# A change to a kernel

A Trainium2 kernel in raw Bass. Each change is traced through the code before it is run; then its result is given, and at the end why.

## The inputs

From the reference program:

~~~python
D_MODEL = 1024
BATCH = 1
SEQ = 1024
DEPTH = 1
DEC_BATCH = 8
DEC_SEQ = 1
PAST_LEN = 8192
PAGE_SIZE = 128
N_META = 16
RMS_EPS = 1e-6
MLA_HEADS = 16
Q_LORA = 384
KV_LORA = 256
NOPE_DIM = 64
ROPE_DIM = 32
V_DIM = D_MODEL // MLA_HEADS
ROPE_THETA = 10000.0
Q_BLOCK = 128
MLA_SCALE = (NOPE_DIM + ROPE_DIM) ** -0.5
NEG_BIG = -1e30
GDN_HEADS = 8
GDN_DK = 128
GDN_DV = D_MODEL // GDN_HEADS
GDN_KEY = GDN_HEADS * GDN_DK
GDN_VAL = GDN_HEADS * GDN_DV
GDN_QKV = 2 * GDN_KEY + GDN_VAL
CONV_W = 4
CHUNK = 64
N_GROUPS = 4
EXPERTS_PER_GROUP = 8
N_EXPERTS = N_GROUPS * EXPERTS_PER_GROUP
TOP_K = 2
D_EXPERT = 256
MOE_BLOCK = 128
OFF_KV = Q_LORA
OFF_QKV = OFF_KV + KV_LORA + ROPE_DIM
OFF_Z = OFF_QKV + GDN_QKV
OFF_B = OFF_Z + GDN_VAL
OFF_A = OFF_B + GDN_HEADS
OFF_GM = OFF_A + GDN_HEADS
OFF_GG = OFF_GM + D_MODEL
D_IN = OFF_GG + D_MODEL
IN_SPLITS = [OFF_KV, OFF_QKV, OFF_Z, OFF_B, OFF_A, OFF_GM, OFF_GG]
kernel_name = 'hybrid_mla_gdn_hmoe_step'
~~~

The reference program's inputs, by name, type and shape:

~~~text
x_prompt: float32 [1, 1024, 1024]
x_sample: float32 [8, 1, 1024]
cache_kv_latent: float32 [1, 640, 128, 256]
cache_k_rope: float32 [1, 640, 128, 32]
page_table: int32 [8, 64]
state_conv: float32 [1, 8, 3, 3072]
state_gdn: float32 [1, 8, 8, 128, 128]
meta_tokens: float32 [16, 1024]
norm_mix: float32 [1, 1024]
w_in: float32 [1, 1024, 6832]
q_norm: float32 [1, 384]
w_uq: float32 [1, 384, 16, 96]
kv_norm: float32 [1, 256]
w_uk: float32 [1, 256, 16, 64]
w_uv: float32 [1, 256, 16, 64]
conv_w: float32 [1, 4, 3072]
a_log: float32 [1, 8]
dt_bias: float32 [1, 8]
gdn_norm: float32 [1, 128]
w_out: float32 [1, 1024, 1024]
norm_ffn: float32 [1, 1024]
w_group: float32 [1, 1024, 4]
b_group: float32 [1, 4]
w_router: float32 [1, 1024, 32]
b_router: float32 [1, 32]
w_gate: float32 [1, 32, 1024, 256]
w_up: float32 [1, 32, 1024, 256]
w_down: float32 [1, 32, 256, 1024]
norm_final: float32 [1024]
~~~

## The kernel

This version passes the check below. Parts that the changes do not touch are left out, as marked.

~~~python
from contextlib import ExitStack
import concourse.bass as bass
from concourse import mybir
F32 = mybir.dt.float32
I32 = mybir.dt.int32
F32R = mybir.dt.float32r
BF16 = mybir.dt.bfloat16
ALU = mybir.AluOpType
ACT = mybir.ActivationFunctionType
AX_X = mybir.AxisListType.X
P = 128
D = 1024
KD = D // P
NS = 8
META = 16
SEQ = 1024
PROMPT = META + SEQ
ROWS = NS + PROMPT
HEAD_ROWS = NS + META
NT = 1 + SEQ // P
TILES = [(0, HEAD_ROWS)] + [(HEAD_ROWS + P * i, P) for i in range(NT - 1)]
CHUNKS = [(NS, META)] + TILES[1:]
EPS = 1e-6
HEADS = 16
QL = 384
KQ = QL // P
CL = 256
NOPE = 64
ROPE = 32
HALF = ROPE // 2
QK = NOPE + ROPE
# ... lines 32 to 44 left out
EXPERTS = GROUPS * PER_GROUP
DE = 256
BLOCKS = (2 * ROWS + EXPERTS * (P - 1) + P - 1) // P
SLOTS = BLOCKS * P
BANK = 512
# ... lines 50 to 64 left out
    def sb(self, name, shape, dt=F32):
        return self.stack.enter_context(self.nc.sbuf_tensor(name, shape, dt))
    def ps(self, name, shape):
        return self.stack.enter_context(self.nc.psum_tensor(name, shape, F32))
    def sem(self, name):
        self.sems.append(self.nc.alloc_semaphore(name=name))
        return self.sems[-1]
# ... lines 72 to 77 left out
def chained(eng, sem):
    count = [0]
    def link(ins):
        count[0] += 1
        ins.then_inc(sem, 1)
        eng.wait_ge(sem, count[0])
# ... lines 84 to 88 left out
        last = nc.tensor.matmul(out, lhs[a], rhs[b], start=(start and i == 0), stop=(stop and i == 2))
    return last
def load_constants(k):
# ... lines 92 to 98 left out
    with k.scope() as s:
        rows = s.sb("vec_rows", [P, P])
# ... lines 101 to 103 left out
        with nc.Block() as block:
            @block.sync
            def _(sp):
# ... lines 107 to 109 left out
                sp.dma_start(rows[V_CONV:V_MIX, :], d["conv_w"].rearrange("a w (j p) -> (a w j) p", p=P)).then_inc(c_loaded, 16)
                sp.dma_start(rows[V_MIX:V_Q, :], d["norm_mix"].rearrange("a (j p) -> (a j) p", p=P)).then_inc(c_loaded, 16)
                sp.dma_start(rows[V_Q:V_GDN, :], d["q_norm"].rearrange("a (j p) -> (a j) p", p=P)).then_inc(c_loaded, 16)
                sp.dma_start(rows[V_GDN:V_GDN + 1, :], d["gdn_norm"]).then_inc(c_loaded, 16)
            @block.vector
            def _(dve):
# ... lines 116 to 118 left out
                nc.vector.memset(rows[:], 0.0).then_inc(c_zero, 1)
# ... lines 120 to 122 left out
            def _(pe):
                pe.wait_ge(c_loaded, 6 * 16)
                nc.tensor.transpose(turned[:], rows[:], k.ident[:]).then_inc(c_turned, 1)
def normalise_input(k):
    nc, d = k.nc, k.dram
    with k.scope() as s:
# ... lines 129 to 135 left out
        zeroed, masked, hi_kept, lo_made = (s.sem(f"na_{n}") for n in ("zeroed", "masked", "hi_kept", "lo_made"))
        squared, meaned, inverted, rooted, scaled, turn_done, kept = (s.sem(f"na_{n}") for n in (
            "squared", "meaned", "inverted", "rooted", "scaled", "turned", "kept"))
        with nc.Block() as block:
            @block.sync
            def _(sp):
                for t, (r0, n) in enumerate(TILES):
# ... lines 143 to 145 left out
                    if t == 0:
                        sp.dma_start(x[0:NS, 0, :], d["x_sample"].rearrange("b t d -> (b t) d")).then_inc(loaded[0], 16)
                        sp.dma_start(x[NS:HEAD_ROWS, 0, :], d["meta_tokens"]).then_inc(loaded[0], 16)
# ... lines 149 to 151 left out
            def _(pool):
                nc.gpsimd.memset(k.qd[:, 0, :], 0.0)
                nc.gpsimd.memset(k.kvd[:, 0, :], 0.0).then_inc(zeroed, 1)
            @block.scalar
            def _(act):
# ... lines 157 to 160 left out
                def keep_hi(t):
                    r0, n = TILES[t]
                    act.wait_ge(masked, t + 1)
                    nc.scalar.copy(k.hT_hi[:, :, r0:r0 + n], m[:, :, 0:n]).then_inc(hi_kept, 1)
# ... lines 165 to 175 left out
            def _(dve):
# ... lines 177 to 189 left out
                for t, (r0, n) in enumerate(TILES):
                    dve.wait_ge(squared, t + 1)
                    nc.vector.tensor_scalar(mean[0:n, t:t + 1], ss[0:n, t:t + 1], 1.0 / D, EPS,
                                            ALU.mult, ALU.add).then_inc(meaned, 1)
# ... lines 194 to 213 left out
def project_input(k):
    nc, d = k.nc, k.dram
    w_in = d["w_in"][0].rearrange("(c p) n -> p c n", p=P)
    projT = d["projT"].rearrange("(g c) p t -> g p c t", c=4)
    with k.scope() as s:
# ... lines 219 to 229 stand in the diff
                (OFF_BA, 2 * GH, [(r0, n, t) for t, (r0, n) in enumerate(CHUNKS)] + [(0, NS, NT)],
                 lambda n, t: k.ba[0:n, t, :])]
        token_units = sum(len(j[2]) for j in jobs)
        assert token_units % 2 == 0
        J = len(jobs)
        runs = [(OFF_QKV, 0, 2, ACT.Copy), (OFF_QKV + 2 * BANK, 2, 4, ACT.Copy), (OFF_QKV + 6 * BANK, 6, 2, ACT.Silu), (OFF_G, 8, 4, ACT.Sigmoid)]
        with nc.Block() as block:
            @block.sync
            def _(sp):
                def load(before, c0, n, first):
                    for x in range(4):
                        if not first or x >= 2:
                            sp.wait_ge(w_split, before * 4 + (x - 1))
                        sp.dma_start(piece[:, x % 2, :, 0:n], w_in[:, 2 * x:2 * x + 2, bass.ds(c0, n)]).then_inc(piece_loaded[x % 2], 16)
                for i, (c0, n, tiles, _) in enumerate(jobs):
                    load(i, c0, n, i == 0)
                for c0, g0, ng, _ in runs:
                    with sp.Fori(0, ng // 2) as i:
# ... lines 248 to 250 left out
            def _(pe):
# ... lines 252 to 262 left out
                for _, g0, ng, _ in runs:
                    with pe.Fori(0, ng // 2) as i:
                        for h in range(2):
                            slot = (J + h) % 2
# ... lines 267 to 276 left out
            def _(dve):
                def split_weights(slot, n, before):
                    for x in range(4):
# ... lines 280 to 286 left out
                        nc.vector.tensor_tensor(w_lo[:, slot, 2 * x:2 * x + 2, 0:n], mine, m[:, :, 0:n], ALU.subtract).then_inc(w_split, 1)
# ... lines 288 to 291 left out
                for _, g0, ng, _ in runs:
                    with dve.Fori(0, ng // 2) as i:
                        for h in range(2):
                            dve.wait_ge(acc_ready, i * 8 + (token_units + 4 * (g0 + h - 1)))
                            split_weights((J + h) % 2, BANK, i * 2 + (J + g0 + h))
            @block.scalar
            def _(act):
                unit = 0
                for i, (c0, n, tiles, to) in enumerate(jobs):
                    for r0, m, t in tiles:
                        act.wait_ge(acc_ready, unit + 1)
                        nc.scalar.activation(to(m, t), acc[0:m, unit % 2, 0, 0:n], ACT.Copy).then_inc(acc_kept, 1)
                        unit += 1
                for _, g0, ng, func in runs:
                    with act.Fori(0, ng // 2) as i:
                        for h in range(2):
                            if g0:
                                act.wait_ge(stored[h], i * 16 + 16 * (g0 // 2))
                            for c4 in range(4):
                                u = 4 * (g0 + h) + c4
                                act.wait_ge(acc_ready, i * 8 + (token_units + u + 1))
                                for b, (a0, a1) in enumerate(SPANS):
                                    last = nc.scalar.activation(out[:, h, c4, a0:a1], acc[:, u % 2, b, 0:a1 - a0], func)
# ... lines 315 to 323 stand in the diff
                            pool.wait_ge(acc_kept, i * 8 + (token_units + 4 * (g0 + h) + 4))
                            pool.dma_start(projT[bass.ds(i * 2 + (g0 + h), 1)].rearrange("g p c t -> p (g c) t"),
                                           out[:, h]).then_inc(stored[h], 16)
# ... lines 327 to 332 stand in the diff
        state_rows = s.sb("cv_state_rows", [3 * NS, 3 * D])
        stateT = s.sb("cv_stateT", [P, GC, 3 * NS])
        x = s.sb("cv_x", [P, 4, ROWS])
        y = s.sb("cv_y", [P, 4, ROWS])
        tail = s.sb("cv_tail", [NS, 3 * D])
        tail_p = s.sb("cv_tail_p", [3, 3 * D])
        norm = s.sb("cv_norm", [P, 4, ROWS])
        tail_ps = s.ps("cv_tail_ps", [NS, 2, BANK])
        sum_ps = s.ps("cv_sum_ps", [P, 2, 3, BANK])
# ... lines 342 to 354 left out
        with nc.Block() as block:
# ... lines 356 to 369 left out
            def _(dve):
# ... lines 371 to 380 left out
                for j in range(GC):
# ... lines 382 to 386 left out
                    for i in range(3):
# ... lines 388 to 391 left out
                        nc.vector.scalar_tensor_tensor(out=yj[:, 0:NS], in0=earlier(j, 2 - i), scalar=w(j, 2 - i),
                                                       in1=yj[:, 0:NS], op0=ALU.mult, op1=ALU.add).then_inc(
# ... lines 394 to 421 left out
            def _(pe):
# ... lines 423 to 438 left out
                for j in range(GC):
# ... lines 440 to 443 left out
                    nc.tensor.transpose(tail_ps[0:3, j % 2, P:2 * P], x[:, j % 4, ROWS - 3:], k.ident[:]).then_inc(tail_turned, 1)
                    if j in BATCH:
                        sums(BATCH[j])
def gdn_gates(k):
    nc, d = k.nc, k.dram
    NB = NT + 1
    with k.scope() as s:
# ... lines 451 to 456 left out
        loaded, step, acted = s.sem("gg_loaded"), s.sem("gg_step"), s.sem("gg_acted")
        sums = s.sem("gg_sums")
        sums_kept, diffed = s.sem("gg_sums_kept"), s.sem("gg_diffed")
        with nc.Block() as block:
# ... lines 461 to 494 left out
            def _(pe):
# ... lines 496 to 499 left out
                nc.tensor.matmul(t_ps[:, 0, :], k.ones[0:META, :], k.g[0:META, 0, :], start=True, stop=True).then_inc(sums, 1)
def gdn_prompt(k):
    nc, d = k.nc, k.dram
    with k.scope() as s:
        levels = s.sb("gp_levels", [P, 7, P])
        S = s.sb("gp_state", [P, GH, DK])
# ... lines 506 to 509 left out
        consts, zeroed = s.sem("gp_consts"), s.sem("gp_zeroed")
# ... lines 511 to 527 left out
        with nc.Block() as block:
# ... lines 529 to 541 left out
            def _(pe):
# ... lines 543 to 547 left out
                for c in range(NT):
# ... lines 549 to 581 left out
                    for l in range(1, LV[c]):
# ... lines 583 to 598 left out
                        if l == 2:
# ... lines 600 to 602 left out
                            else:
                                pe.wait_ge(zeroed, 1)
# ... lines 605 to 625 left out
            def _(dve):
                nc.vector.memset(S[:], 0.0).then_inc(zeroed, 1)
                dve.wait_ge(consts, 16)
                for c in range(NT):
# ... lines 630 to 647 left out
                    nc.vector.tensor_tensor(ktok[0:n], ps[0][0:n], k.left[0:n, c, :].unsqueeze(2).to_broadcast([n, GH, P]), ALU.mult).then_inc(ktok_kept, 1)
# ... lines 649 to 655 left out
                    for l in range(1, LV[c]):
# ... lines 657 to 663 left out
                        if l == 2:
# ... lines 665 to 668 left out
                            nc.vector.tensor_tensor(r[0:n], r[0:n], k.beta[0:n, c, :].unsqueeze(2).to_broadcast([n, GH, P]), ALU.mult).then_inc(r_ready, 1)
# ... lines 670 to 672 left out
                    nc.vector.tensor_tensor(S[:], decayed[:], ps[2][:], ALU.add).then_inc(S_ready, 1)
            @block.gpsimd
            def _(pool):
                pool.wait_ge(consts, 16)
                pool.wait_ge(zeroed, 1)
                for c in range(NT):
                    sl, n = cols(c)
                    pool.wait_ge(local, 4 * c + 4)
                    for l in range(LV[c]):
# ... lines 682 to 686 left out
                        nc.gpsimd.tensor_tensor(B[0:n, :, 0:n], LT[0:n, :, 0:n],
                                                levels[0:n, l, 0:n].unsqueeze(1).to_broadcast([n, GH, n]), ALU.mult).then_inc(masked, 1)
                        if l == 1:
                            pool.wait_ge(exps, 2 * c + 1)
                            for i, to in ((GH, kg), (0, qg)):
                                nc.gpsimd.tensor_tensor(to[:, :, 0:n], k.convT[:, i:i + GH, sl], row_exp[:, :, 0:n], ALU.mult).then_inc(scaled_k, 1)
                        if l == 2:
                            if c:
                                pool.wait_ge(S_ready, c)
                            nc.gpsimd.tensor_tensor(decayed[:], S[:], k.total_exp[:, c, :].unsqueeze(2).to_broadcast([P, GH, DK]), ALU.mult).then_inc(S_decayed, 1)
# ... lines 697 to 718 left out
def gdn_sample(k):
# ... lines 720 to 722 left out
    with k.scope() as s:
        S = k.sample_state
# ... lines 725 to 734 left out
        rows = s.ps("gs_rows", [pairs, 2, P])
        upd = s.ps("gs_upd", [P, 2, 4, P])
        loaded, stored = s.sem("gs_loaded"), s.sem("gs_stored")
        pe_step, step, scaled, owned, updated, added = (s.sem(f"gs_{n}") for n in ("pe_step", "step", "scaled", "owned", "updated", "added"))
        with nc.Block() as block:
# ... lines 740 to 749 left out
            def _(pe):
# ... lines 751 to 753 left out
                nc.tensor.transpose(rows[:, 0, :], kq[:, 0], k.ident[:]).then_inc(pe_step, 1)
# ... lines 755 to 759 left out
                nc.tensor.transpose(rows[:, 1, :], delta[:], k.ident[:]).then_inc(pe_step, 1)
# ... lines 761 to 766 left out
            def _(pool):
                pool.wait_ge(step, 2)
                pool.wait_ge(pe_step, 2)
                for h in range(GH):
                    nc.gpsimd.tensor_tensor(S[:, :, h, :], S[:, :, h, :], gb[:, 0, h, :].unsqueeze(2).to_broadcast([P, NS, DK]), ALU.mult).then_inc(scaled, 1)
            @block.vector
            def _(dve):
# ... lines 774 to 792 left out
                V.tensor_tensor(oT[:], qs[:], t[:], ALU.add).then_inc(step, 1)
                dve.wait_ge(pe_step, 3)
                V.tensor_copy(drow[:], rows[:, 1, :]).then_inc(step, 1)
                dve.wait_ge(step, 7)
                def pick(g):
                    if g >= 2:
                        dve.wait_ge(updated, g - 1)
                    V.tensor_tensor(own[:, g % 2], drow[:].unsqueeze(1).to_broadcast([pairs, 4, P]),
                                    k.ident[0:pairs, 4 * g:4 * g + 4].unsqueeze(2).to_broadcast([pairs, 4, P]), ALU.mult).then_inc(owned, 1)
                pick(0)
                for g in range(N4):
# ... lines 804 to 809 left out
                    V.tensor_tensor(mine, mine, upd[:, g % 2], ALU.add).then_inc(added, 1)
# ... lines 811 to 816 left out
        squared, summed, logged, rooted, step, done = (s.sem(f"ge_{n}") for n in ("squared", "summed", "logged", "rooted", "step", "done"))
# ... lines 818 to 875 left out
def mla_latents(k):
    nc, d = k.nc, k.dram
    with k.scope() as s:
# ... lines 879 to 886 left out
        loaded, step, acted, turn_done, turn_kept = (s.sem(f"ml_{n}") for n in ("loaded", "step", "acted", "turned", "kept"))
        stored = s.sem("ml_stored")
        with nc.Block() as block:
            @block.sync
            def _(sp):
# ... lines 892 to 896 left out
                for c in range(KQ):
                    sp.dma_start(k.wuq[:, c, :, 0:QK], d["w_uq"][0, c * P:(c + 1) * P]).then_inc(k.w_loaded, 16)
                sp.dma_start(k.wuk[:], d["w_uk"][0].rearrange("(c p) h n -> p c (h n)", p=P)).then_inc(k.w_loaded, 16)
                sp.dma_start(k.turns_of[NOPE:P, :], d["c_ropeT"]).then_inc(k.w_loaded, 16)
                sp.wait_ge(step, 7)
                lat, ro = kvd[:, :, 0:CL], pad[:, :, NOPE:QK]
                for name, src, w in (("latent", lat, CL), ("rope", ro, ROPE)):
                    op, os = d[f"new_{name}_prompt"][0, 0], d[f"new_{name}_sample"][0, :, 0, :]
                    sp.dma_start(os, src[0:NS, 0, :]).then_inc(stored, 16)
                    sp.dma_start(op[0:META], src[NS:HEAD_ROWS, 0, :]).then_inc(stored, 16)
                    sp.dma_start(op[META:].rearrange("(t p) c -> p t c", p=P), src[:, 1:, :]).then_inc(stored, 16)
                sp.wait_ge(stored, 16 * 6)
            @block.vector
            def _(dve):
# ... lines 911 to 915 left out
                cos, sin = rope[:, :, 0:HALF], rope[:, :, HALF:ROPE]
# ... lines 917 to 932 left out
                for t, (r0, n) in enumerate(TILES):
# ... lines 934 to 937 left out
                    nc.vector.tensor_tensor(k.qlT[:, :, r0:r0 + n], bank[:, 1, 0:KQ * P].rearrange("p (c r) -> p c r", c=KQ)[:, :, 0:n],
                                            k.vecT[:, V_Q:V_GDN].unsqueeze(2).to_broadcast([P, KQ, n]), ALU.mult).then_inc(turn_kept, 1)
            @block.scalar
            def _(act):
                act.wait_ge(step, 1)
                act.wait_ge(loaded, 64)
                at = 0
                for t, (r0, n) in enumerate(TILES):
                    for i, (src, w) in enumerate(((kvd, CL), (qd, QL))):
                        if at:
                            act.wait_ge(acted, at)
# ... lines 949 to 953 left out
            def _(pe):
                pe.wait_ge(step, 7)
                for t, (r0, n) in enumerate(TILES):
# ... lines 957 to 961 left out
                    nc.tensor.transpose(bank[0:QK, 0, 2 * P:2 * P + n], pad[0:n, t, :], eye)
                    for c in range(KQ):
                        last = nc.tensor.transpose(bank[:, 1, c * P:c * P + n], qd[0:n, t, c * P:(c + 1) * P], eye)
                    last.then_inc(turn_done, 1)
def attend_prompt(k):
    nc, d = k.nc, k.dram
    PAIRS = HEADS // 2
    PER = 2 * NT
# ... lines 970 to 999 stand in the diff
            hp, i = divmod(u, PER)
            t, a = divmod(i, 2)
            n = CHUNKS[t][1]
            kl = META + P * t
            base = 0 if a == 0 else 3 * BANK - max(0, kl - 2 * BANK)
            return hp, t, a, n, kl, base
# ... lines 1006 to 1011 left out
        def keys(j):
            return (0, META) if j == 0 else (META + P * (j - 1), P)
        def pieces(a, b):
            while a < b:
                e = min(b, (a // BANK + 1) * BANK)
                yield a, e
                a = e
# ... lines 1019 to 1026 stand in the diff
                def load(hp):
                    sp.dma_start(gm[:, hp % 2, NS:], d["projT"][GM0 + hp, :, NS:]).then_inc(pair_loaded[hp % 2], 16)
                    sp.dma_start(mix[:, hp % 2, NS:], d["mixT"][hp, :, NS:]).then_inc(pair_loaded[hp % 2], 16)
                sp.dma_start(future32[:], d["c_future"]).then_inc(loaded, 16)
                load(0)
                load(1)
                for hp in range(PAIRS):
                    sp.wait_ge(mixed, NT * (hp + 1))
                    sp.dma_start(d["mixT"][hp, :, NS:], mix[:, hp % 2, NS:]).then_inc(pair_stored[hp % 2], 16)
                    if hp + 2 < PAIRS:
                        sp.wait_ge(pair_stored[hp % 2], 16 * (hp // 2 + 1))
                        load(hp + 2)
                for i in range(2):
                    sp.wait_ge(pair_stored[i], 16 * PAIRS // 2)
            @block.gpsimd
# ... lines 1042 to 1060 stand in the diff
                    mixes[0] += 1
                    pool.wait_ge(gated, w + 1)
                    pool.wait_ge(roped, turns[0])
                    mine = mix[:, hp % 2, r0:r0 + n]
                    nc.gpsimd.tensor_tensor(mine, mine, og[:, w % 2, 0:n], ALU.add).then_inc(mixed, 1)
                for i in range(4):
# ... lines 1067 to 1077 stand in the diff
                    if u >= 5 and u % 2 == 1:
                        mix_in((u - 5) // 2)
# ... lines 1080 to 1102 stand in the diff
                                nc.tensor.matmul(mid[:, a * HEAD_ROWS:(a + 1) * HEAD_ROWS], k.wuq[:, c, 2 * hp + a, :], k.qlT[:, c, 0:HEAD_ROWS],
                                                 start=(c == 0), stop=(c == KQ - 1))
                        for c in range(2):
                            last = nc.tensor.matmul(mid[:, 2 * HEAD_ROWS:2 * HEAD_ROWS + META], k.wuk[:, c, hp * P:(hp + 1) * P], k.latT[:, c, NS:HEAD_ROWS],
                                                    start=(c == 0), stop=(c == 1))
                    last.then_inc(mid_made, 1)
                def make_values(j):
# ... lines 1110 to 1113 left out
                    for b in range(2):
                        for c in range(2):
                            last = nc.tensor.matmul(sc[0:n, 3 * (j % 2) + b, :], k.latT[:, c, r0:r0 + n], k.wuv[:, c, b * BANK:(b + 1) * BANK],
                                                    start=(c == 0), stop=(c == 1))
                    last.then_inc(v_made, 1)
                def scores(u, middle):
                    hp, t, a, n, kl, base = shape(u)
                    r0, slot = CHUNKS[t][0], 2 * (hp % 2) + a
# ... lines 1122 to 1128 stand in the diff
                            last = nc.tensor.matmul(scf[0:n, x:e], eye[0:n, 0:n], future[0:n, x - m0:e - m0], start=False, stop=True, skip_group_check=True)
                    return last
                def has_middle(u):
                    return shape(u)[4] > 2 * BANK
# ... lines 1133 to 1142 left out
                def values(w):
                    hp, t = divmod(w, NT)
# ... lines 1145 to 1148 left out
                    for j in range(t + 1):
                        kn = keys(j)[1]
                        for a in range(2):
                            h = 2 * hp + a
                            last = nc.tensor.matmul(op[a * NOPE:(a + 1) * NOPE, 0:n], val[0:kn, j, h * NOPE:(h + 1) * NOPE],
# ... lines 1154 to 1157 left out
                for j in range(NT):
                    make_values(j)
                    if j < STEPS:
# ... lines 1161 to 1164 left out
                pe.wait_ge(eyes, 1)
                for u in range(U + 3):
                    if 2 <= u < U + 2:
                        turn(u - 2)
# ... lines 1169 to 1177 stand in the diff
                        if not has_middle(u):
                            last.then_inc(scored, 1)
                        if step_of(u):
                            make(*step_of(u))
                    if u >= 4 and u % 2 == 0:
                        values((u - 4) // 2)
# ... lines 1184 to 1217 stand in the diff
                    dve.wait_ge(scored, u + 1)
                    nc.vector.reduce_max(mx[0:n, i:i + 1], scf[0:n, base:base + kl], AX_X).then_inc(maxed, 1)
                    dve.wait_ge(maxed, u + 1)
                    nc.vector.tensor_scalar(nm[0:n, i:i + 1], mx[0:n, i:i + 1], -MLA_SCALE, None, ALU.mult).then_inc(negated, 1)
                def normalise(u):
                    hp, t, a, n, kl, base = shape(u)
# ... lines 1224 to 1228 left out
                def gate(w):
                    hp, t = divmod(w, NT)
# ... lines 1231 to 1240 left out
                for j in range(NT):
                    n = CHUNKS[j][1]
                    dve.wait_ge(v_made, j + 1)
                    nc.vector.tensor_copy(val[0:n, j, 0:BANK], sc[0:n, 3 * (j % 2), :]).then_inc(v_kept_v, 1)
                    if j < STEPS:
# ... lines 1246 to 1252 left out
                        softmax_max(u)
                        if step_of(u):
                            take(*step_of(u))
# ... lines 1256 to 1275 stand in the diff
                    for g in range(first[u], first[u + 1]):
                        x0, x1 = groups[g][1:]
                        act.wait_ge(p_turned, g + 1)
                        if w >= 2 and g == first[u]:
                            act.wait_ge(valued, w - 1)
                        if x0 == 0:
                            last = nc.scalar.copy(pT[0:META, w % 2, a, 0, 0:n], tp[0:META, g % 2, 0, 0:n])
                        lo = max(x0, 1)
                        if x1 > lo:
                            last = nc.scalar.copy(pT[:, w % 2, a, lo:x1, 0:n], tp[:, g % 2, lo - x0:x1 - x0, 0:n])
                        last.then_inc(pT_kept, 1)
                act.wait_ge(k.w_loaded, 16 * 6)
                w = k.wuq[:].rearrange("p c h n -> p (c h) n")
                nc.scalar.copy(w[:, :, QK:QK + HALF], w[:, :, NOPE + HALF:QK])
                nc.scalar.copy(w[:, :, QK + HALF:P], w[:, :, NOPE:NOPE + HALF]).then_inc(swapped, 1)
                for j in range(NT):
                    n = CHUNKS[j][1]
                    act.wait_ge(v_made, j + 1)
                    nc.scalar.copy(val[0:n, j, BANK:], sc[0:n, 3 * (j % 2) + 1, :]).then_inc(v_kept_a, 1)
                    if j < STEPS:
                        take(0, j)
                for u in range(U + 2):
                    if u >= 2:
                        keep_turned(u - 2)
                    if u < U:
                        hp, t, a, n, kl, base = shape(u)
# ... lines 1302 to 1309 left out
def attend_sample(k):
    nc, d = k.nc, k.dram
    R = 8
    G = PAGES * PAGE // (P * R)
    STEPS = 2 * G
    W = HEADS
    with k.scope() as s:
# ... lines 1317 to 1329 left out
        wuk = spare[:, 0:2 * HEADS * NOPE].rearrange("p (c n) -> p c n", c=2)
# ... lines 1331 to 1343 left out
        sc = s.ps("as_s", [P, 2, BANK])
        pp = s.ps("as_pp", [P, R, P])
        vp = s.ps("as_v", [P, BANK])
        scf = sc[:].rearrange("p a n -> p (a n)")
# ... lines 1348 to 1357 left out
        with nc.Block() as block:
            @block.sync
            def _(sp):
                sp.dma_start(table[:], d["page_table"].rearrange("b n -> (b n)").partition_broadcast(P)).then_inc(placed, 16)
                sp.dma_start(place[:], d["c_place"]).then_inc(placed, 16)
                sp.dma_start(wuk, d["w_uk"][0].rearrange("(c p) h n -> p c (h n)", p=P)).then_inc(loaded, 16)
# ... lines 1364 to 1371 left out
            def _(pool):
# ... lines 1373 to 1379 left out
                for t in range(STEPS):
# ... lines 1381 to 1389 left out
                    for b4 in range(4):
                        b = 4 * (t % 2) + b4
                        at = bass.IndirectOffsetOnAxis(ap=rows_of[:, t // 2, b:b + 1], axis=0)
                        nc.gpsimd.indirect_dma_start(out=lat[:, t % 3, b4, :], out_offset=None, in_=lat_rows, in_offset=at).then_inc(pages[t % 3], 16)
                        nc.gpsimd.indirect_dma_start(out=rop[:, t % 3, b4, :], out_offset=None, in_=rop_rows, in_offset=at).then_inc(pages[t % 3], 16)
                regroup(STEPS - 1)
            def chunk_kept(eng, g):
                half, c = divmod(g, 9)
                if c % 2 == 0:
                    eng.wait_ge(kept_a, 5 * half + c // 2 + 1)
                else:
                    eng.wait_ge(kept_v, 4 * half + c // 2 + 1)
            @block.tensor
            def _(pe):
# ... lines 1404 to 1417 left out
                nc.tensor.transpose(vp[0:ROPE, 272:272 + NS], k.new_row[:, CL:CK], k.ident[0:NS, 0:NS]).then_inc(set_pe, 1)
# ... lines 1419 to 1437 left out
                def score(t, half):
                    q = t % 2
                    pe.wait_ge(kept_a, 10 * t + 5 * half + 5)
                    pe.wait_ge(kept_v, 8 * t + 4 * half + 4)
# ... lines 1442 to 1502 left out
            def _(dve):
# ... lines 1504 to 1507 left out
                for i in range(4):
                    rows = slice(32 * i, 32 * i + 32)
# ... lines 1510 to 1512 left out
                for i in range(4):
                    rows = slice(32 * i, 32 * i + 32)
# ... lines 1515 to 1517 left out
                nc.vector.tensor_scalar(rows_of[:], gap[:], float(PAGE // R), place[:, 1:2], ALU.mult, ALU.add).then_inc(rows_made, 1)
# ... lines 1519 to 1521 left out
                for u in range(8):
                    dve.wait_ge(set_pe, u + 1)
                    nc.vector.tensor_copy(wukT[:, 2 * u:2 * u + 2, :], tp[0:NOPE, u % 2, :].rearrange("p (h c) -> p h c", h=2)).then_inc(setup, 1)
# ... lines 1525 to 1531 left out
                def keep(t, half):
                    for c in range(1, 9, 2):
                        g = 18 * t + 9 * half + c
                        dve.wait_ge(turned, g + 1)
                        if t:
                            dve.wait_ge(scored, 2 * (t - 1) + half + 1)
                        nc.vector.tensor_copy(cT[:, half, c, :], tp[:, g % 3, :]).then_inc(kept_v, 1)
# ... lines 1539 to 1548 left out
                def collect(t):
                    q, x = t % 2, (t // 2) % 2
                    dve.wait_ge(pv_done, t + 1)
                    nc.vector.scalar_tensor_tensor(out=acc[:, q, :], in0=acc[:, q, :], scalar=corr[:, q, x:x + 1], in1=vp[:, 0:CL],
                                                   op0=ALU.mult, op1=ALU.add).then_inc(acc_kept, 1)
                for t in range(STEPS):
# ... lines 1555 to 1561 left out
                    nc.vector.reduce_max(mh[:, 0:1], sc[:, 0, :], AX_X).then_inc(halfmax, 1)
# ... lines 1563 to 1565 left out
                    nc.vector.reduce_max(mh[:, 1:2], sc[:, 1, :], AX_X).then_inc(halfmax, 1)
# ... lines 1567 to 1580 left out
                dve.wait_ge(acc_kept, STEPS)
# ... lines 1582 to 1603 left out
            def _(act):
                def keep(t, half):
                    for c in range(0, 9, 2):
                        g = 18 * t + 9 * half + c
                        act.wait_ge(turned, g + 1)
                        if t:
                            act.wait_ge(scored, 2 * (t - 1) + half + 1)
                        nc.scalar.copy(cT[:, half, c, :], tp[:, g % 3, :]).then_inc(kept_a, 1)
                def keep_p(t):
# ... lines 1613 to 1615 left out
                    nc.scalar.copy(pT[:, 0:4, :], pp[:, 0:4, :]).then_inc(p_kept_a, 1)
                for t in range(STEPS):
# ... lines 1618 to 1626 left out
                    nc.scalar.activation(pr[:], scf, ACT.Exp, bias=nm[:, q, x:x + 1], scale=MLA_SCALE, accum_out=rs[:, q, x:x + 1]).then_inc(expd, 1)
# ... lines 1628 to 1632 left out
def project_output(k):
    nc, d = k.nc, k.dram
    NL = GROUPS + EXPERTS
    with k.scope() as s:
# ... lines 1637 to 1655 left out
        with nc.Block() as block:
            @block.sync
            def _(sp):
                def load_x(t):
                    if t == 0:
                        sp.dma_start(x[0:NS, 0, :], d["x_sample"].rearrange("b t d -> (b t) d")).then_inc(x_loaded[0], 16)
                        sp.dma_start(x[NS:HEAD_ROWS, 0, :], d["meta_tokens"]).then_inc(x_loaded[0], 16)
# ... lines 1663 to 1667 left out
                def load_mix(i):
                    a, e = MIX_PARTS[i]
                    rows = slice(TILES[a][0], TILES[e - 1][0] + TILES[e - 1][1])
                    sp.dma_start(mix[:, :, rows], d["mixT"][:, :, rows].rearrange("c p r -> p c r")).then_inc(mix_loaded[i], 16)
# ... lines 1672 to 1736 left out
            def _(dve):
                nc.vector.memset(k.logits[:], 0.0)
                dve.wait_ge(loaded, 16 * 5)
                def keep_logits(t):
                    n = TILES[t][1]
                    dve.wait_ge(routed, t + 1)
                    nc.vector.tensor_tensor(k.logits[0:n, t, :], lps[0:n, 0:NL], br[0:n, :], ALU.add).then_inc(logits_kept, 1)
# ... lines 1744 to 1781 left out
def route(k):
    nc, d = k.nc, k.dram
    with k.scope() as s:
        before = s.sb("ro_before", [P, P])
# ... lines 1786 to 1788 left out
        zero = s.sb("ro_zero", [P, BLOCKS], I32)
# ... lines 1790 to 1793 left out
        base = s.sb("ro_base", [P, NT + 1, EXPERTS])
# ... lines 1795 to 1801 left out
        loaded, step, acted, summed = s.sem("ro_loaded"), s.sem("ro_step"), s.sem("ro_acted"), s.sem("ro_summed")
        exps_asked, weights_asked, counted, placed = (s.sem(f"ro_{n}") for n in ("exps_asked", "weights_asked", "counted", "placed"))
        cleared, zeroed, scattered = s.sem("ro_cleared"), s.sem("ro_zeroed"), s.sem("ro_scattered")
# ... lines 1805 to 1899 left out
def experts(k):
# ... lines 1901 to 1905 left out
    with k.scope() as s:
# ... lines 1907 to 1929 left out
        def turns(eng, body):
# ... lines 1931 to 2065 left out
def combine(k):
    nc, d = k.nc, k.dram
    with k.scope() as s:
# ... lines 2069 to 2075 left out
        half, added, squared, meaned, inverted, rooted, normed = (s.sem(f"co_{n}") for n in (
# ... lines 2077 to 2153 left out
        k.q0T = k.sb("q0T", [QK, HEADS, NS])
        k.new_row = k.sb("new_row", [NS, CK])
        with k.scope() as s:
            k.latT = s.sb("latT", [P, 2, ROWS])
            k.qlT = s.sb("qlT", [P, KQ, ROWS])
            k.ropeT = s.sb("ropeT", [QK, ROWS])
            k.turns_of = s.sb("turns_of", [P, ROWS])
            k.wuq = s.sb("wuq", [P, KQ, HEADS, P])
            k.wuk = s.sb("wuk", [P, 2, HEADS * NOPE])
# ... lines 2163 to 2171 left out
        k.turns = k.sb("turns", [1, 1], I32)
# ... lines 2173 to 2199 left out
    for t, (r0, n) in enumerate(TILES):
# ... lines 2201 to 2238 left out
~~~

## The check

Each version is built for the chip and then run in the instruction-level simulator with its race detector on. The run must end, and the outputs must be finite and agree with the reference within bounds. A version can fail by a data race, a semaphore race, a deadlock, NaN or inf, wrong values, a read of memory that it has not written, or a refusal by the build. The simulator fills memory that was never written with NaN and refuses most reads of bytes that still belong to an earlier tile.

## Change 1, to the kernel above

~~~diff
--- before.py
+++ after.py
@@ -219,11 +219,13 @@
         w_hi, w_lo = (s.sb(f"pi_w_{n}", [P, 2, KD, BANK], F32R) for n in ("hi", "lo"))
         piece, m = s.sb("pi_piece", [P, 2, 2, BANK]), s.sb("pi_m", [P, 2, BANK])
         out = s.sb("pi_out", [P, 2, 4, ROWS])
+        zero = s.sb("pi_zero", [P, P])
         acc = s.ps("pi_acc", [P, 2, 3, BANK])
         piece_loaded = [s.sem(f"pi_piece_loaded{i}") for i in range(2)]
         acc_ready, acc_kept = s.sem("pi_acc_ready"), s.sem("pi_acc_kept")
         stored = [s.sem(f"pi_stored{i}") for i in range(2)]
         latents_out, masked, w_split = s.sem("pi_latents_out"), s.sem("pi_masked"), s.sem("pi_w_split")
+        zero_made, zeroed = s.sem("pi_zero_made"), s.sem("pi_zeroed")
         whole = [(r0, n, t) for t, (r0, n) in enumerate(TILES)]
         jobs = [(0, QL, whole, lambda n, t: k.qd[0:n, t, :]),
                 (QL, CK, whole, lambda n, t: k.kvd[0:n, t, :]),
@@ -315,9 +317,14 @@
                                 last.then_inc(acc_kept, 1)
             @block.gpsimd
             def _(pool):
+                nc.gpsimd.memset(zero[:], 0.0).then_inc(zero_made, 1)
                 pool.wait_ge(acc_kept, 2 * NT)
                 pool.dma_start(d["latents"][:, :, 0:QL], k.qd[:]).then_inc(latents_out, 16)
                 pool.dma_start(d["latents"][:, :, QL:], k.kvd[:]).then_inc(latents_out, 16)
+                pool.wait_ge(zero_made, 1)
+                with pool.Fori(2 * ROWS // P, BLOCKS) as b:
+                    pool.dma_start(d["expert_out"][bass.ds(b * P, P), :].rearrange("p (x n) -> p x n", n=P),
+                                   zero[:].unsqueeze(1).to_broadcast([P, D // P, P])).then_inc(zeroed, 16)
                 for _, g0, ng, _ in runs:
                     with pool.Fori(0, ng // 2) as i:
                         for h in range(2):
@@ -327,6 +334,7 @@
                 for h in range(2):
                     pool.wait_ge(stored[h], 16 * 6)
                 pool.wait_ge(latents_out, 32)
+                pool.wait_ge(zeroed, 16 * (BLOCKS - 2 * ROWS // P))
 def convolve(k):
     nc, d = k.nc, k.dram
     with k.scope() as s:
@@ -970,30 +978,28 @@
     U = PAIRS * PER
     W = PAIRS * NT
     STEPS = 7
-    STEP_AT = {2: 0, 3: 1, 4: 2, 5: 3, 6: 4, 8: 5, 10: 6}
+    STEP_AT = {2: 0, 3: 1, 4: 2, 5: 3, 6: 4, 7: 5, 8: 6}
+    STEP_BANK = (2, 1, 4, 2, 1, 4, 2)
     HALVES = [(HEAD_ROWS, HEAD_ROWS + BANK), (HEAD_ROWS + BANK, ROWS)]
     with k.scope() as s:
         val = s.sb("at_val", [P, NT, D])
-        qT = s.sb("at_qT", [QK, 4, ROWS])
+        qT = s.sb("at_qT", [P, 4, ROWS])
         keyT = s.sb("at_keyT", [QK, 4, PROMPT])
         future32, future, eye = s.sb("at_future32", [P, P]), s.sb("at_future", [P, P], BF16), s.sb("at_eye", [P, P], BF16)
         gm, mix = s.sb("at_gm", [P, 2, ROWS]), s.sb("at_mix", [P, 2, ROWS])
         p = s.sb("at_p", [P, 3, PROMPT])
         pT = s.sb("at_pT", [P, 2, 2, NT, P])
         og = s.sb("at_og", [P, 2, P])
-        tc, ts = (s.sb(f"at_{n}", [P, 2, BANK]) for n in ("tc", "ts"))
-        zero = s.sb("at_zero", [P, P])
+        tc, ts = (s.sb(f"at_{n}", [QK, BANK]) for n in ("tc", "ts"))
         mx, nm, l, il = (s.sb(f"at_{n}", [P, 2]) for n in ("mx", "nm", "l", "il"))
         sc = s.ps("at_sc", [P, 5, BANK])
         scf = sc[:].rearrange("p b n -> p (b n)")
-        mid = sc[:, 2, :]
         tp = s.ps("at_tp", [P, 2, 4, P])
         op = s.ps("at_op", [P, BANK])
         loaded, eyes, swapped, spread = (s.sem(f"at_{n}") for n in ("loaded", "eyes", "swapped", "spread"))
         pair_loaded, pair_stored = ([s.sem(f"at_{n}{i}") for i in range(2)] for n in ("pair_loaded", "pair_stored"))
         v_made, v_kept_a, v_kept_v = (s.sem(f"at_{n}") for n in ("v_made", "v_kept_a", "v_kept_v"))
-        mid_made, mid_kept_a, mid_kept_v, roped = (s.sem(f"at_{n}") for n in ("mid_made", "mid_kept_a", "mid_kept_v", "roped"))
-        zero_made, zeroed = s.sem("at_zero_made"), s.sem("at_zeroed")
+        mid_made, mid_kept_a, mid_kept_v, half_roped, roped = (s.sem(f"at_{n}") for n in ("mid_made", "mid_kept_a", "mid_kept_v", "half_roped", "roped"))
         scored, maxed, negated, expd, inverted, normed = (s.sem(f"at_{n}") for n in ("scored", "maxed", "negated", "expd", "inverted", "normed"))
         p_turned, pT_kept, valued, gated, mixed = (s.sem(f"at_{n}") for n in ("p_turned", "pT_kept", "valued", "gated", "mixed"))
         def shape(u):
@@ -1019,8 +1025,12 @@
         def step_of(u):
             hp, i = divmod(u, PER)
             return (hp + 1, STEP_AT[i]) if i in STEP_AT and hp + 1 < PAIRS else None
-        def rope_step(hp, step):
-            return 5 * hp + (step if step < 4 else 4)
+        def mid_of(hp, step):
+            return sc[:, STEP_BANK[step] if hp else 2, :]
+        def wait_kept(eng, hp, step):
+            eng.wait_ge(mid_kept_a, STEPS * hp + step + 1)
+            if hp or step > 3:
+                eng.wait_ge(mid_kept_v, 3 * hp + max(0, step - 3))
         with nc.Block() as block:
             @block.sync
             def _(sp):
@@ -1042,19 +1052,28 @@
             def _(pool):
                 mixes, turns = [0], [0]
                 def turn_rope(hp, step):
-                    r = rope_step(hp, step)
-                    turns[0] += 1
+                    slot = 2 * (hp % 2)
+                    pool.wait_ge(mid_kept_a, STEPS * hp + step + 1)
                     if mixes[0]:
                         pool.wait_ge(mixed, mixes[0])
-                    pool.wait_ge(mid_kept_v, STEPS * hp + step + 1)
+                    if turns[0]:
+                        pool.wait_ge(roped, turns[0])
                     if step < 4:
-                        a, half = divmod(step, 2)
-                        c0, c1 = HALVES[half]
-                        nc.gpsimd.tensor_tensor(qT[NOPE:QK, 2 * (hp % 2) + a, c0:c1], tc[NOPE:QK, r % 2, 0:c1 - c0], ts[NOPE:QK, r % 2, 0:c1 - c0], ALU.add).then_inc(roped, 1)
+                        c0, c1 = HALVES[step % 2]
+                        x, y = (qT[rows, slot + step // 2, c0:c1] for rows in (slice(NOPE, QK), slice(QK, P)))
+                        cos, sin = k.turns_of[NOPE:QK, c0:c1], k.turns_of[QK:P, c0:c1]
+                        z, zs = (v[NOPE:QK, :] for v in (tc, ts))
                     else:
-                        x, y = (v[NOPE:QK, r % 2, 0:2 * HEAD_ROWS].rearrange("p (a r) -> p a r", a=2) for v in (tc, ts))
-                        nc.gpsimd.tensor_tensor(k.q0T[NOPE:QK, 2 * hp:2 * hp + 2, :], x[:, :, 0:NS], y[:, :, 0:NS], ALU.add)
-                        nc.gpsimd.tensor_tensor(qT[NOPE:QK, 2 * (hp % 2):2 * (hp % 2) + 2, 0:HEAD_ROWS], x, y, ALU.add).then_inc(roped, 1)
+                        x, y = (qT[rows, slot:slot + 2, 0:HEAD_ROWS] for rows in (slice(NOPE, QK), slice(QK, P)))
+                        cos, sin = (k.turns_of[rows, 0:HEAD_ROWS].unsqueeze(1).to_broadcast([ROPE, 2, HEAD_ROWS]) for rows in (slice(NOPE, QK), slice(QK, P)))
+                        z, zs = (v[NOPE:QK, 0:2 * HEAD_ROWS].rearrange("p (a r) -> p a r", a=2) for v in (tc, ts))
+                    nc.gpsimd.tensor_tensor(z, x, cos, ALU.mult).then_inc(half_roped, 1)
+                    nc.gpsimd.tensor_tensor(zs, y, sin, ALU.mult).then_inc(half_roped, 1)
+                    turns[0] += 1
+                    pool.wait_ge(half_roped, 2 * turns[0])
+                    if step == 6:
+                        nc.gpsimd.tensor_tensor(k.q0T[NOPE:QK, 2 * hp:2 * hp + 2, :], z[:, :, 0:NS], zs[:, :, 0:NS], ALU.add)
+                    nc.gpsimd.tensor_tensor(x, z, zs, ALU.add).then_inc(roped, 1)
                 def mix_in(w):
                     hp, t = divmod(w, NT)
                     r0, n = CHUNKS[t]
@@ -1067,11 +1086,6 @@
                     last = nc.gpsimd.tensor_copy(keyT[NOPE:QK, i, :], k.ropeT[NOPE:QK, NS:])
                 last.then_inc(spread, 1)
                 pool.wait_ge(spread, 1)
-                nc.gpsimd.memset(zero[:], 0.0).then_inc(zero_made, 1)
-                pool.wait_ge(zero_made, 1)
-                with pool.Fori(2 * ROWS // P, BLOCKS) as b:
-                    pool.dma_start(d["expert_out"][bass.ds(b * P, P), :].rearrange("p (x n) -> p x n", n=P),
-                                   zero[:].unsqueeze(1).to_broadcast([P, D // P, P])).then_inc(zeroed, 16)
                 for step in (0, 1, 2, 3, 6):
                     turn_rope(0, step)
                 for u in range(U + 4):
@@ -1080,23 +1094,26 @@
                     step = step_of(u) if u < U else None
                     if step and step[1] not in (4, 5):
                         turn_rope(*step)
-                pool.wait_ge(zeroed, 16 * (BLOCKS - 2 * ROWS // P))
             @block.tensor
             def _(pe):
                 def make(hp, step):
-                    at = STEPS * hp + step
-                    if at:
-                        pe.wait_ge(mid_kept_a, at)
-                        pe.wait_ge(mid_kept_v, at)
+                    mid = mid_of(hp, step)
+                    if hp and step >= 3:
+                        wait_kept(pe, hp, step - 3)
+                    elif step:
+                        if hp == 0:
+                            wait_kept(pe, hp, step - 1)
+                    elif hp:
+                        wait_kept(pe, hp - 1, STEPS - 1)
                     if step < 4:
                         a, half = divmod(step, 2)
                         c0, c1 = HALVES[half]
                         for c in range(KQ):
-                            last = nc.tensor.matmul(mid[:], k.wuq[:, c, 2 * hp + a, :], k.qlT[:, c, c0:c1], start=(c == 0), stop=(c == KQ - 1))
+                            last = nc.tensor.matmul(mid, k.wuq[:, c, 2 * hp + a, :], k.qlT[:, c, c0:c1], start=(c == 0), stop=(c == KQ - 1))
                     elif step < 6:
                         c0, c1 = HALVES[step - 4]
                         for c in range(2):
-                            last = nc.tensor.matmul(mid[:], k.wuk[:, c, hp * P:(hp + 1) * P], k.latT[:, c, c0:c1], start=(c == 0), stop=(c == 1))
+                            last = nc.tensor.matmul(mid, k.wuk[:, c, hp * P:(hp + 1) * P], k.latT[:, c, c0:c1], start=(c == 0), stop=(c == 1))
                     else:
                         for a in range(2):
                             for c in range(KQ):
@@ -1122,7 +1139,7 @@
                     for x, e in pieces(base, base + kl):
                         if (x // BANK == 2) != middle:
                             continue
-                        last = nc.tensor.matmul(scf[0:n, x:e], qT[:, slot, r0:r0 + n], keyT[:, slot, x - base:e - base], start=True, stop=False, skip_group_check=True)
+                        last = nc.tensor.matmul(scf[0:n, x:e], qT[0:QK, slot, r0:r0 + n], keyT[:, slot, x - base:e - base], start=True, stop=False, skip_group_check=True)
                     m0 = base + kl - n
                     for x, e in pieces(m0, m0 + n):
                         if (x // BANK == 2) == middle:
@@ -1169,9 +1186,10 @@
                     if u < U:
                         hp, t, a = shape(u)[0:3]
                         if t == 0 and a == 0:
-                            pe.wait_ge(mid_kept_a, STEPS * (hp + 1))
-                            pe.wait_ge(mid_kept_v, STEPS * (hp + 1))
+                            wait_kept(pe, hp, STEPS - 1)
                             pe.wait_ge(roped, 5 * (hp + 1))
+                        if t == 4 and hp + 1 < PAIRS:
+                            wait_kept(pe, hp + 1, 4 + a)
                         if u >= 2:
                             pe.wait_ge(expd, u - 1)
                         last = scores(u, False)
@@ -1184,34 +1202,21 @@
                     if u < U and has_middle(u):
                         pe.wait_ge(expd, u)
                         if hp + 1 < PAIRS:
-                            pe.wait_ge(mid_kept_a, STEPS * (hp + 2))
-                            pe.wait_ge(mid_kept_v, STEPS * (hp + 2))
+                            wait_kept(pe, hp + 1, STEPS - 1)
                         scores(u, True).then_inc(scored, 1)
             @block.vector
             def _(dve):
                 def take(hp, step):
-                    at = STEPS * hp + step
-                    dve.wait_ge(mid_made, at + 1)
-                    slot = 2 * (hp % 2)
                     if step < 4:
-                        r = rope_step(hp, step)
-                        c0, c1 = HALVES[step % 2]
-                        if r >= 2:
-                            dve.wait_ge(roped, r - 1)
-                        nc.vector.tensor_tensor(tc[NOPE:QK, r % 2, :], mid[NOPE:QK, :], k.turns_of[NOPE:QK, c0:c1], ALU.mult)
-                        nc.vector.tensor_tensor(ts[NOPE:QK, r % 2, :], mid[QK:P, :], k.turns_of[QK:P, c0:c1], ALU.mult).then_inc(mid_kept_v, 1)
-                    elif step < 6:
+                        return
+                    mid = mid_of(hp, step)
+                    dve.wait_ge(mid_made, STEPS * hp + step + 1)
+                    slot = 2 * (hp % 2) + 1
+                    if step < 6:
                         c0, c1 = HALVES[step - 4]
-                        nc.vector.tensor_copy(keyT[0:NOPE, slot + 1, c0 - NS:c1 - NS], mid[NOPE:P, :]).then_inc(mid_kept_v, 1)
+                        nc.vector.tensor_copy(keyT[0:NOPE, slot, c0 - NS:c1 - NS], mid[NOPE:P, :]).then_inc(mid_kept_v, 1)
                     else:
-                        r = rope_step(hp, step)
-                        if r >= 2:
-                            dve.wait_ge(roped, r - 1)
-                        for to, rows in ((tc, slice(NOPE, QK)), (ts, slice(QK, P))):
-                            nc.vector.tensor_tensor(to[NOPE:QK, r % 2, 0:2 * HEAD_ROWS].rearrange("p (a r) -> p a r", a=2),
-                                                    mid[rows, 0:2 * HEAD_ROWS].rearrange("p (a r) -> p a r", a=2),
-                                                    k.turns_of[rows, 0:HEAD_ROWS].unsqueeze(1).to_broadcast([ROPE, 2, HEAD_ROWS]), ALU.mult)
-                        nc.vector.tensor_copy(keyT[0:NOPE, slot + 1, 0:META], mid[NOPE:P, 2 * HEAD_ROWS:2 * HEAD_ROWS + META]).then_inc(mid_kept_v, 1)
+                        nc.vector.tensor_copy(keyT[0:NOPE, slot, 0:META], mid[NOPE:P, 2 * HEAD_ROWS:2 * HEAD_ROWS + META]).then_inc(mid_kept_v, 1)
                 def softmax_max(u):
                     hp, t, a, n, kl, base = shape(u)
                     i = u % 2
@@ -1256,20 +1261,20 @@
             @block.scalar
             def _(act):
                 def take(hp, step):
-                    at = STEPS * hp + step
-                    act.wait_ge(mid_made, at + 1)
+                    mid = mid_of(hp, step)
+                    act.wait_ge(mid_made, STEPS * hp + step + 1)
                     slot = 2 * (hp % 2)
                     if step < 4:
                         c0, c1 = HALVES[step % 2]
-                        nc.scalar.copy(qT[0:NOPE, slot + step // 2, c0:c1], mid[0:NOPE, :]).then_inc(mid_kept_a, 1)
+                        nc.scalar.copy(qT[:, slot + step // 2, c0:c1], mid).then_inc(mid_kept_a, 1)
                     elif step < 6:
                         c0, c1 = HALVES[step - 4]
                         nc.scalar.copy(keyT[0:NOPE, slot, c0 - NS:c1 - NS], mid[0:NOPE, :]).then_inc(mid_kept_a, 1)
                     else:
-                        q = mid[0:NOPE, 0:2 * HEAD_ROWS].rearrange("p (a r) -> p a r", a=2)
-                        nc.scalar.copy(qT[0:NOPE, slot:slot + 2, 0:HEAD_ROWS], q)
-                        nc.scalar.copy(k.q0T[0:NOPE, 2 * hp:2 * hp + 2, :], q[:, :, 0:NS])
-                        nc.scalar.copy(keyT[0:NOPE, slot, 0:META], mid[0:NOPE, 2 * HEAD_ROWS:2 * HEAD_ROWS + META]).then_inc(mid_kept_a, 1)
+                        q = mid[:, 0:2 * HEAD_ROWS].rearrange("p (a r) -> p a r", a=2)
+                        nc.scalar.copy(k.q0T[0:NOPE, 2 * hp:2 * hp + 2, :], q[0:NOPE, :, 0:NS])
+                        nc.scalar.copy(keyT[0:NOPE, slot, 0:META], mid[0:NOPE, 2 * HEAD_ROWS:2 * HEAD_ROWS + META])
+                        nc.scalar.copy(qT[:, slot:slot + 2, 0:HEAD_ROWS], q).then_inc(mid_kept_a, 1)
                 def keep_turned(u):
                     n = shape(u)[3]
                     w, a = divmod(u, 2)
~~~

### Trace

1. The hunks in order.
 - project_input: new `zero` [P,P] and semaphores `zero_made` and `zeroed`. Pool gains the memset, the `Fori` of zero DMAs into `expert_out`, and a closing wait.
 - attend_prompt declarations: `STEP_AT` moves steps 5 and 6 to i=7 and i=8. `STEP_BANK` is new, `qT` grows to P partitions, `tc`/`ts` shrink to [QK,BANK], and `half_roped` is new.
 - Helpers: `mid_of` and `wait_kept` replace `mid` and `rope_step`.
 - Pool: `turn_rope` now multiplies and adds, and the zero loop leaves.
 - PE: new waits in `make`, a wait at t == 4, and `qT[0:QK]` in the scores.
 - DVE: `take` does nothing for steps 0 to 3 and only copies keys after that.
 - ACT: `take` copies all 128 rows of mid into `qT`.

2. The moved zeroing. 2*ROWS//P = 2096//128 = 16, and BLOCKS = (2096+4064+127)//128 = 49. That is 33 DMAs, and the closing wait asks for 16*33 = 528, the exact total. The source is `zero`, written by the memset, and `pool.wait_ge(zero_made, 1)` stands before the loop. The buffer is freed only after the closing wait. `expert_out` is filled earlier than before, so its later writers remain behind it.

3. Space. The visible items in project_input per partition are `out` 33536, weights 65536, `piece` 8192, `m` 4096 and `zero` 512. Persistent hT_hi and hT_lo are probably 33536 each, `qd` 13824 and `kvd` 10368, giving about 203136 against about 212,800. Constants and small buffers are in left-out lines, so no full total can be formed; the growth is 512 bytes. attend_prompt shrinks: `tc` and `ts` fall by 4096 together, `zero` leaves, and `qT` costs the same per partition.

4. Which score tiles use which banks? kl = 16+128t. With a=0 the base is 0: bank 0 for t<=3, banks 0 and 1 for t>=4, and 16 columns of bank 2 at t=8 (kl=1040). With a=1 the base is 1536: bank 3, plus bank 4 from t=4. At t=8 the base is 1520, which touches bank 2. Mids go to bank 2 (i=2), 1 (i=3), 4 (i=4), 2 (i=5), 1 (i=6), 4 (i=7), 2 (i=8).

5. Could a mid overwrite scores still being read? Bank 1 was last read by tile 18hp-2 of the previous pair. `make` at u=18hp+3 follows `pe.wait_ge(expd, u - 1)`, which covers tiles to 18hp+1. Bank 4 at u=18hp+4 needs tile 18hp-1, also covered. Bank 2 at u=18hp+2 needs tile 18hp-1, covered by expd to 18hp. For the first pair, banks 1 and 4 held values read by ACT before its first exp; at u=3 the PE has waited for expd 2, and ACT's queue is strict FIFO.

6. Could scores overwrite a mid? At i=8, bank 1 is written after `wait_kept(pe, hp + 1, 4 + a)` with a=0, step 4, its last user. At i=9, a=1 waits for step 5, the last user of bank 4. Bank 2 at i=16 and 17 follows `wait_kept(pe, hp + 1, STEPS - 1)`. The last pair makes no mids.

7. Mid after mid. For hp=1, step 3 (bank 2) waits for step 0, step 4 (bank 1) for step 1, step 5 (bank 4) for step 2 and step 6 (bank 2) for step 3. Step 0 waits for (0,6), which also covers steps 1 and 2. For hp=0 everything is bank 2 and each step waits for its predecessor.

8. Counts. ACT increments `mid_kept_a` in every step: 7 per pair. DVE increments `mid_kept_v` in steps 4, 5 and 6: 3 per pair. `wait_kept(0,6)` asks 7 and 3; (1,4) asks 12 and 4; (7,6) asks 56 and 24. `roped` rises by 5 per pair (0,1,2,3,6), matching `5 * (hp + 1)`. All producers are single engines.

9. `turn_rope` by hand, first call. The wait is mid_kept_a >= 1 and nothing is waited on `roped`. Both products increment `half_roped` to 2, turns becomes 1, and the wait for 2 precedes the add into `x`. The second call waits roped >= 1 before rewriting z and zs. Call 40 waits for half_roped 80. Step 6's unincremented q0T add reads z and zs ahead of the final add. Do Pool cores let the next call overwrite z too early? Each core takes instructions in order and owns its partitions, and the final add completes on all cores before `roped`, so every share of the q0T add is finished.

10. Who orders Pool's new reads of `k.turns_of`? ACT executes `act.wait_ge(k.w_loaded, 16 * 6)` before its first take, and Pool waits on `mid_kept_a`, so the load is ordered before it. Rows 96 to 127 of `qT` are written by ACT under the same increment. Operand shapes are [32,512] or [32,2,24]. Inputs of each product start on the same partition (64/64, 96/96); the second writes at 64, an output shift. The Trainium skill page on GPSIMD speaks of cores working on their own partitions and states no refusal of a shifted output. This remains a small doubt.

11. Can ACT overwrite `qT` slots too early? Pair hp+1 reuses the slots of hp-1. PE issues `make(hp+1, 0)` after all scores of hp-1, MATMULs complete in order, and ACT waits for `mid_made`. Pool's accesses to hp-1 finished before those scores, through `roped`. The same chain covers `keyT`.

12. Simultaneous PSUM readers. In steps 4 and 5, ACT reads rows 0:64 and DVE rows 64:128, different quadrants. In step 6 ACT's final copy reads `mid[:, 0:2 * HEAD_ROWS]` on all rows, while DVE reads `mid[NOPE:P, 48:64]` of the same bank. Nothing orders the two. The Trainium skill's PSUM page says two reading engines on one bank and quadrant collide on silicon. Both are reads at disjoint columns, so no data hazard exists; a detector keyed on a write would be silent, one modelling banks between readers would report it. ACT first makes two copies from rows 0:64, which separates them in time without ordering them. This is a real open place.

13. Cycles? At u=9 PE waits for takes of u=7. ACT then needs scored(7) and turned tile 5, both issued by PE before; DVE needs maxima to tile 7. At u=8 `make` step 6 waits for takes of u=5. Pool's turn at u=8 needs mix 1, whose values PE issued at u=6. PE waits on `roped` only at the next pair. No loop appears; some DVE lines are left out.

14. Weighing. Bank, count and order checks close. The riskiest access is ACT's full-height read of bank 2 in step 6 beside DVE's key copy; it touches no written bytes, and PE's reuse is closed by `wait_kept`. The shifted Pool output and unseen space come next. The forecast is a pass, with a bank conflict between readers as the main alternative.

Verdict before the run: it passes the check (chance of passing: 70 in 100).

### Result

The version failed with a data race.

~~~text
PsumBankConflict: PSUM bank conflict (core 0): Activation READ(at_sc) and the earlier DVE READ(at_sc) both use PSUM bank 2, partitions 64-95, and nothing orders them: the earlier instruction is DVE instruction #880 and engine Activation is only synchronized with DVE instructions through #878.
Prior Instruction I-13506 : DVE TensorCopy wait:S[at_mid_made]>=7 out=[dt.float32@at_keyT_set+1040:[[4160, 64], [1, 16]]] in=[dt.float32@at_sc_set+164912:[[2560, 64], [1, 16]]]  update:S[at_mid_kept_v]++1
Current Instruction I-14961 : ACT TensorCopy out=[dt.float32@at_qT_set:[[4192, 128], [1048, 2], [1, 24]]] in=[dt.float32@at_sc_set+1024:[[2560, 128], [1, 48]]]  update:S[at_mid_kept_a]++1
~~~

## Trying a fix

Step 12 found it: ACT's final step-6 copy of `mid` on all rows (I-14961) and DVE's key copy (I-13506, #880) both read bank 2, partitions 64-95, unordered; ACT is synchronized only through #878. The widened copy needs a wait on DVE's third `mid_kept_v` increment of the pair.

~~~diff
--- before.py
+++ after.py
@@ -1275,4 +1275,5 @@
                         nc.scalar.copy(k.q0T[0:NOPE, 2 * hp:2 * hp + 2, :], q[0:NOPE, :, 0:NS])
                         nc.scalar.copy(keyT[0:NOPE, slot, 0:META], mid[0:NOPE, 2 * HEAD_ROWS:2 * HEAD_ROWS + META])
+                        act.wait_ge(mid_kept_v, 3 * hp + 3)
                         nc.scalar.copy(qT[:, slot:slot + 2, 0:HEAD_ROWS], q).then_inc(mid_kept_a, 1)
                 def keep_turned(u):
~~~

DVE adds three increments per pair, at steps 4, 5 and 6, so `3 * hp + 3` is reached exactly when its step-6 copy has finished. That copy needs `mid_made` and the maximum of the same tile, whose scores PE issued earlier, so no cycle shows; ACT's left-out lines make this only likely. Steps 4 and 5 read disjoint quadrants, and steps 0 to 3 have one reader. No space or count changes. A later fault hidden behind this one is the main risk. Chance of passing: 82 in 100.

The patched version passed the check.

The pass confirms that the added wait closes the reported conflict without a deadlock in the simulator; the patched version was not run on a chip. It cures the fault: ACT's last copy can no longer overlap DVE's key copy, and the widened copy itself stays. The forecast's "the maximum of the same tile" does not fit pair 0, whose step 6 is taken in the set-up loop before any maximum. Its view of cycles rests partly on left-out lines.

## Why change 1 failed

The rule that decides the case is that two engines in one bank and quadrant need an order, even when both only read, and read disjoint columns. The message applies it, and the Trainium skill's PSUM page agrees: on trn2, overlapping ScalarE and VectorE reads raise `PSUM_COLLISION` and mostly return wrong data. On a chip the copied values can therefore be wrong when the copies overlap in time (not run).

Before the change, ACT read `mid[0:NOPE, 0:2 * HEAD_ROWS]` and DVE read rows from NOPE up, so their quadrants were disjoint.

The trace in hindsight. Step 12 wrote "Nothing orders the two", then let the pair go with "Both are reads at disjoint columns, so no data hazard exists". Step 14 repeated this as "it touches no written bytes". It was assumed, without support, that a detector might be keyed on a write. Step 12's claim that ACT's two earlier copies separate the reads in time does not hold either: nothing fixes when DVE starts its copy, so it can still overlap ACT's third. The page cited in step 12 counts reads against reads by bank and quadrant, and the result counts this conflict as a data race.

Step 10's doubt over the shifted Pool output was not borne out: the patched version keeps that access, was built and passed. Cores are counted from each operand's start, so inputs at 64 or 96 and an output at 64 use the same cores. The counts in step 8 hold, and the patched version builds its wait on them.

To carry over. When a change widens one engine's PSUM read to more partitions, list every other engine's access to that bank by 32-partition quadrant. Demand an order for each shared quadrant, reads against reads and disjoint columns included.
